# A change to a kernel

A Trainium2 kernel in Tile for eight cores. Each change is traced through the code before it is run; then its result is given, and at the end why.

## The inputs

From the reference program:

~~~python
D_MODEL = 1024
BATCH = 1
SEQ = 256
DEPTH = 2
N_MIXERS = 2
N_CONV_LAYERS = (DEPTH + 1) // 2
N_POOL_LAYERS = DEPTH // 2
CONV_WIDTH = 3
POOL_WINDOWS = (2, 4, 8, 16)
N_POOL_GROUPS = len(POOL_WINDOWS)
POOL_GROUP_W = D_MODEL // N_POOL_GROUPS
N_KEYS = 128
N_EXPERTS = N_KEYS * N_KEYS
PEER_HEADS = 8
PEER_TOPK = 16
D_QUERY = 256
D_HALF = D_QUERY // 2
TOK_CHUNK = 128
N_MOD = 6
EPS = 1e-6
kernel_name = "hybrid_shortconv_pool_peer_adaln"
_drawn_inputs = setup_float32
def setup_float32(seed: int = 0) -> dict:
    key = jax.random.key(0)
    ks = jax.random.split(key, 20)
    D = D_MODEL
    nrm = lambda k, shape, s: jax.random.normal(k, shape, jnp.float32) * s
    inv = D ** -0.5
    return {
        "x": nrm(ks[0], (BATCH, SEQ, D), 1.0),
        "c": nrm(ks[1], (BATCH, D), 1.0),
        "norm1_g": 1.0 + nrm(ks[2], (DEPTH, D), 0.05),
        "norm2_g": 1.0 + nrm(ks[3], (DEPTH, D), 0.05),
        "w_mod": nrm(ks[4], (DEPTH, D, N_MOD * D), 0.5 * inv),
        "b_mod": nrm(ks[5], (DEPTH, N_MOD * D), 0.02),
        "conv_w_in": nrm(ks[6], (N_CONV_LAYERS, D, 3 * D), inv),
        "conv_w": nrm(ks[7], (N_CONV_LAYERS, CONV_WIDTH, D), CONV_WIDTH ** -0.5),
        "conv_w_out": nrm(ks[8], (N_CONV_LAYERS, D, D), inv),
        "pool_w_in": nrm(ks[9], (N_POOL_LAYERS, D, D), inv),
        "pool_w_grp": nrm(ks[10], (N_POOL_LAYERS, N_POOL_GROUPS, POOL_GROUP_W, POOL_GROUP_W), POOL_GROUP_W ** -0.5),
        "pool_scale": 1.0 + nrm(ks[11], (N_POOL_LAYERS, D), 0.1),
        "pool_w_out": nrm(ks[12], (N_POOL_LAYERS, D, D), inv),
        "peer_w_q": nrm(ks[13], (DEPTH, D, PEER_HEADS * D_QUERY), inv),
        "peer_k1": nrm(ks[14], (DEPTH, N_KEYS, D_HALF), D_HALF ** -0.5),
        "peer_k2": nrm(ks[15], (DEPTH, N_KEYS, D_HALF), D_HALF ** -0.5),
        "peer_u": nrm(ks[16], (DEPTH, N_EXPERTS, D), inv),
        "peer_v": nrm(ks[17], (DEPTH, N_EXPERTS, D), 0.5),
        "final_g": 1.0 + nrm(ks[18], (D,), 0.05),
    }
def setup_float32(seed=0):
    import zlib
    import numpy as np
    out = dict(_drawn_inputs(seed))
    spreads = {}
    factors = {}
    for name, (base, spread) in spreads.items():
        noise = np.random.default_rng([zlib.crc32(name.encode()), seed]).standard_normal(out[name].shape)
        drawn = base * np.exp(spread * noise) if base else spread * noise
        out[name] = __import__('jax').numpy.asarray(drawn.astype(out[name].dtype))
    for name, factor in factors.items():
        out[name] = (out[name] * factor).astype(out[name].dtype)
    return out
def setup_inputs():
    return {k: jnp.asarray(v).astype(jnp.bfloat16) for k, v in setup_float32(0).items()}
~~~

## The kernel

This version passes the check below. Lines that stand in the diff are not repeated here, as marked.

~~~python
import contextlib
import numpy as np
import concourse.bass as bass
from concourse import mybir
BF = mybir.dt.bfloat16
F32 = mybir.dt.float32
I32 = mybir.dt.int32
ACT = mybir.ActivationFunctionType
OP = mybir.AluOpType
AX = mybir.AxisListType
ENG = mybir.EngineType
GROUPS = [list(range(8))]
ALL = ("core_a", "core_b", "hbm")
EPS = 1e-6
WINDOWS = (2, 4, 8, 16)
IN_FLIGHT = 4
BLOCKS = ((0, 2, 16), (2, 8, 5), (8, 16, 1))
NCAND = sum((hi - lo) * n for lo, hi, n in BLOCKS)
def input_shard_spec():
    return {
        "conv_w": (None, None, ALL),
        "conv_w_out": (None, None, ALL),
        "pool_w_in": (None, None, ALL),
        "pool_w_out": (None, None, ALL),
        "peer_w_q": (None, None, ALL),
        "peer_u": (None, ALL, None),
        "peer_v": (None, ALL, None),
    }
def kernel(tc, ins, outs):
    nc = tc.nc
    out = outs[0]
    pid = nc.sync.partition_id()
    cnt = np.zeros((8, 128, 260), np.float32)
    for r in range(8):
        g = r // 2
        cnt[r, :, 0:256] = 1.0 / np.minimum(np.arange(256) + 1, WINDOWS[g])
        for s in range(4):
            cnt[r, :, 256 + s] = 1.0 if s <= g else 0.0
    cnt_dram = nc.inline_tensor(cnt, name="pool_cnt")
    with contextlib.ExitStack() as es:
        W = es.enter_context(tc.sbuf_pool(name="w", bufs=1))
        PU = es.enter_context(tc.psum_pool(name="pu", bufs=2))
# ... lines 43 to 49 stand in the diff
        def dep(a, b):
            tc.add_manual_dep(a.ins, b.ins.name, mybir.DependencyInfo(mybir.DependencyClass.Sync, mybir.DependencyReason.DATA), reason="throttle")
        def load(dst, src, after=None):
            i = nc.sync.dma_start(out=dst, in_=src)
            if len(loads) >= IN_FLIGHT:
                dep(i, loads[-IN_FLIGHT])
            if after is not None:
# ... lines 57 to 62 stand in the diff
        xin = T([128, 2, 1024], BF, "xin", tag="grecv0")
        x_src = ins["x"][0, :, :].rearrange("(i p) d -> p i d", p=128)
        wm_src = [ins["w_mod"][l, :, :].rearrange("(k p) n -> p k n", p=128) for l in range(2)]
        wma = T([128, 8, 256], BF, "wma", tag="wp")
# ... lines 67 to 73 stand in the diff
        nc.scalar.dma_start(out=rowb[32:40, :], in_=ins["final_g"][:].rearrange("(k p) -> k p", p=128))
        nc.scalar.dma_start(out=rowb[40:48, :], in_=ins["pool_scale"][:, :].rearrange("o (k p) -> (o k) p", p=128))
        nc.scalar.dma_start(out=rowb[48:51, :], in_=ins["conv_w"][0, :, :])
        ident = T([128, 128], BF, "ident")
        nc.gpsimd.memset(ident[:], 1.0)
        nc.gpsimd.affine_select(out=ident[:], in_=ident[:], compare_op=OP.is_equal, fill=0.0, base=0,
                                pattern=[[-1, 128]], channel_multiplier=1)
        ones = T([128, 128], BF, "ones")
        nc.vector.memset(ones[:], 1.0)
        iota_r = T([128, 128, 8], BF, "iota_r")
        nc.gpsimd.iota(iota_r[:], pattern=[[1, 128], [0, 8]], base=0, channel_multiplier=0, allow_small_or_imprecise_dtypes=True)
        idx_n = T([128, 2, 128], I32, "idx_n")
        nc.gpsimd.iota(idx_n[:], pattern=[[0, 2], [1, 128]], base=0, channel_multiplier=0)
        idx_c = T([128, NCAND], I32, "idx_c")
        off = 0
        for lo, hi, n in BLOCKS:
            m = (hi - lo) * n
            nc.gpsimd.iota(idx_c[:, off:off + m].rearrange("p (a b) -> p a b", b=n), pattern=[[16, hi - lo], [1, n]], base=16 * lo, channel_multiplier=0)
            off += m
        iota16 = T([128, 16], I32, "iota16")
        nc.gpsimd.iota(iota16[:], pattern=[[1, 16]], base=0, channel_multiplier=0)
        def gather(every, mine, pattern="R p f -> S p R f"):
            with tc.collective(replica_groups=GROUPS, shared_outs=[every[:]], sems=1) as cc:
                (recv,) = cc.sems
                inc = cc.remote_dma_broadcast_einops(every[:], mine[:], remote_sem=recv, repeat=pattern)
                cc.wait_inc(recv, inc, acquire=[every[:]])
        def alltoall(dst, src, pattern="R p S f -> S p R f"):
            with tc.collective(replica_groups=GROUPS, shared_outs=[dst[:]], sems=1) as cc:
                (recv,) = cc.sems
                inc = cc.remote_dma_broadcast_einops(dst[:], src[:], remote_sem=recv, rearrange=pattern)
                cc.wait_inc(recv, inc, acquire=[dst[:]])
        def rsqrt(dst, src, name):
            n = src.shape[-1]
            ms = T([128, n], F32, f"ms_{name}", tag=f"ms{n}")
            t = T([128, n], F32, f"nt_{name}", tag=f"nt{n}")
            nc.vector.tensor_scalar(ms[:], src, 1.0 / 1024, EPS, op0=OP.mult, op1=OP.add)
            yi = dst.bitcast(I32)
            nc.vector.tensor_scalar(yi, ms[:].bitcast(I32), 1, 0x7fffffff, op0=OP.logical_shift_right, op1=OP.bitwise_xor)
            nc.vector.tensor_scalar(yi, yi, 0x5f3759df - 0x7fffffff, None, op0=OP.add)
            for _ in range(2):
                nc.vector.tensor_tensor(t[:], dst, dst, OP.mult)
                nc.vector.scalar_tensor_tensor(t[:], t[:], -0.5, ms[:], op0=OP.mult, op1=OP.mult)
                nc.vector.scalar_tensor_tensor(dst, t[:], 1.5, dst, op0=OP.add, op1=OP.mult)
        pca = PS.tile([128, 104], BF, name="pca", tag="s")
        nc.tensor.transpose(pca[:], rowa[:], ident[0:104, 0:104])
        ca = T([128, 104], F32, "ca")
        nc.vector.tensor_copy(ca[:], pca[:])
        th = T([128, 8], F32, "th")
        nc.scalar.activation(th[:], ca[:, 96:104], ACT.Tanh, scale=0.5)
        nc.vector.tensor_scalar(th[:], th[:], 0.5, 0.5, op0=OP.mult, op1=OP.add)
        cact = T([128, 8], BF, "cact")
        nc.vector.tensor_tensor(cact[:], th[:], ca[:, 96:104], OP.mult)
        def gemv(wm, n, name):
            ps = PS.tile([128, n], F32, name="pmod", tag="s")
            for j in range(n):
# ... lines 129 to 138 stand in the diff
        rst = T([128, 2], F32, "rst")
        nc.scalar.activation(junk[:, 0, :], xin[:, 0, :], ACT.Square, accum_out=ssum[:, 0:1])
        nc.vector.scalar_tensor_tensor(junk[:, 1, :], xin[:, 1, :], 1.0, xin[:, 1, :], op0=OP.mult, op1=OP.mult, accum_out=ssum[:, 1:2])
# ... lines 142 to 152 stand in the diff
        load(xown_in[:], ins["x"][0, bass.ds(pid * 32, 32), :])
# ... lines 154 to 166 stand in the diff
        scale_col(A0[:], ma[:, 8:16], 0)
        h0 = T([128, 8, 256], BF, "h0", tag="grecv1")
        for q in range(2):
            pt = PT.tile([128, 4, 256], BF, name="pt", tag="pt")
            for k in range(4):
                for i in range(2):
                    nc.tensor.transpose(pt[:, k, i * 128:(i + 1) * 128], xn[:, i, (4 * q + k) * 128:(4 * q + k + 1) * 128], ident[:])
            for k in range(4):
                kk = 4 * q + k
                if k % 2 == 0:
                    nc.vector.tensor_scalar(h0[:, kk, :], pt[:, k, :], A0[:, kk:kk + 1], ma[:, kk:kk + 1], op0=OP.mult, op1=OP.add)
                else:
                    nc.scalar.activation(h0[:, kk, :], pt[:, k, :], ACT.Identity, scale=A0[:, kk:kk + 1], bias=ma[:, kk:kk + 1])
        pb = PU.tile([128, 256], F32, name="pb", tag="u")
        pcu = PU.tile([128, 2, 256], F32, name="pcu", tag="u")
        for q, dst in ((1, pcu[:, 0, :]), (2, pcu[:, 1, :]), (0, pb[:])):
            for k in range(8):
                nc.tensor.matmul(dst, cwin[:, q, k, :], h0[:, k, :], start=k == 0, stop=k == 7)
        cg = T([128, 256], F32, "cg", tag="f0")
        nc.scalar.copy(cg[:], pcu[:, 0, :])
        v = T([128, 272], F32, "v", tag="f1")
        nc.vector.memset(v[:, 0:2], 0.0)
        nc.vector.tensor_tensor(v[:, 2:258], cg[:], pcu[:, 1, :], OP.mult)
        cv = T([128, 272], F32, "cv", tag="f2")
        nc.vector.tensor_scalar(cv[:, 0:256], v[:, 0:256], cb[:, 48:49], None, op0=OP.mult)
        nc.vector.scalar_tensor_tensor(cv[:, 0:256], v[:, 1:257], cb[:, 49:50], cv[:, 0:256], op0=OP.mult, op1=OP.add)
        nc.vector.scalar_tensor_tensor(cv[:, 0:256], v[:, 2:258], cb[:, 50:51], cv[:, 0:256], op0=OP.mult, op1=OP.add)
        gs = T([128, 256], BF, "gs")
        nc.vector.tensor_tensor(gs[:], cv[:, 0:256], pb[:], OP.mult)
        ga = T([128, 8, 256], BF, "ga", tag="gsend1")
        gather(ga, gs)
        px = PS.tile([128, 8, 32], BF, name="px", tag="s")
        for k in range(8):
# ... lines 200 to 206 stand in the diff
            n = x.shape[-1]
# ... lines 208 to 214 stand in the diff
            ys = T([128, 8, 32], BF, f"ys{l}", tag="ys")
# ... lines 216 to 221 stand in the diff
            nc.gpsimd.tensor_tensor(xa[:], xr[:], bc(a, 32), OP.mult)
            sq = T([128, 8, 32], BF, "sq")
            nc.scalar.activation(sq[:], xr[:], ACT.Square)
            ps = PS.tile([128, 32], F32, name="pn", tag="s")
            for k in range(8):
                nc.tensor.matmul(ps[:], ones[:], sq[:, k, :], start=k == 0, stop=k == 7)
            r = T([128, 32], F32, "rstd")
            rsqrt(r[:], ps[:], "n")
            rb = r[:].unsqueeze(1).to_broadcast([128, 8, 32])
            if b is None:
                nc.vector.tensor_tensor(dst, xa[:], rb, OP.mult)
            else:
                nc.vector.tensor_tensor(xa[:], xa[:], rb, OP.mult)
                nc.vector.tensor_tensor(dst, xa[:], bc(b, 32), OP.add)
        mb = T([128, 32], F32, "mb")
# ... lines 237 to 469 stand in the diff
        wins = [T([128, 272], F32, f"win{s}", tag=f"f{s % 2}") for s in range(2)]
        up = T([128, 272], F32, "up", tag="f2")
        for t in (up, *wins):
            nc.gpsimd.memset(t[:, 0:16], 0.0)
        nc.vector.tensor_copy(up[:, 16:272], pup[:])
        src = up
        for s in range(4):
            dst = wins[s % 2]
            n = 1 << s
            nc.vector.scalar_tensor_tensor(dst[:, 16:272], src[:, 16 - n:272 - n], cnt_sb[:, 256 + s:257 + s], src[:, 16:272], op0=OP.mult, op1=OP.add)
            src = dst
        nc.vector.tensor_tensor(src[:, 16:272], src[:, 16:272], cnt_sb[:, 0:256], OP.mult)
        pooled = T([128, 256], BF, "pooled", tag="gs")
# ... lines 483 to 490 stand in the diff
        for k in range(8):
            j, b = k // 2, k % 2
            nc.tensor.transpose(pf[32 * j:32 * j + 32, b * 128:(b + 1) * 128], fin[:, k, :], ident[:])
        fo = T([128, 256], BF, "fo", tag="gs")
        nc.vector.tensor_copy(fo[:], pf[:])
        fall = T([128, 8, 256], BF, "fall", tag="hT")
        gather(fall, fo)
        for j in range(4):
            eng = nc.sync if j % 2 == 0 else nc.scalar
            eng.dma_start(out=out[0, :, j * 256:(j + 1) * 256].rearrange("(r t) f -> t r f", r=8), in_=fall[32 * j:32 * j + 32])
~~~

## The check

Each version is built for the chip and then run in the instruction-level simulator with its race detector on. The run must end, and the outputs must be finite and agree with the reference within bounds. A version can fail by a data race, a semaphore race, a deadlock, NaN or inf, wrong values, a read of memory that it has not written, or a refusal by the build. The simulator fills memory that was never written with NaN and refuses most reads of bytes that still belong to an earlier tile. Tile gives a tile its slot at its first write; tiles of one tag take their slots in the order in which the code first writes them, while other ready work may be reordered; a deadlock over slots is found when the kernel is built. The race detector takes semaphore waits and drains, with what follows from them, as order. Queue order serves between TensorE's matmuls and transposes, except in the row-tile case below; on another engine it does not order a compute instruction's write after an earlier compute instruction's read, whatever the distance. It also counts as data races, when nothing orders them, two engines on one PSUM bank and 32-partition quadrant, reads included; two matmuls from different row tiles of one tiling mode into one bank and quadrant; and two Pool instructions in which different Q7 cores both read or both write the same 16 partitions, the cores being counted from each operand's start partition. A wait on an engine's compute instruction covers its earlier compute instructions. Most reads of SBUF or PSUM bytes last written under another tensor's name are refused, padding included.

## Change 1, to the kernel above

~~~diff
--- before.py
+++ after.py
@@ -43,7 +43,7 @@
         PT = es.enter_context(tc.psum_pool(name="pt", bufs=2))
         PV = es.enter_context(tc.psum_pool(name="pv", bufs=2))
         PS = es.enter_context(tc.psum_pool(name="ps", bufs=2))
-        es.enter_context(tc.manual_schedule(engines={ENG.SP}))
+        es.enter_context(tc.manual_schedule())
         def T(shape, dt, name, tag=None, bufs=1):
             return W.tile(shape, dt, name=name, tag=tag or name, bufs=bufs)
         loads = []
@@ -57,6 +57,9 @@
                 dep(i, after)
             loads.append(i)
             return i
+        warm = T([128, 1], F32, "warm")
+        nc.vector.memset(warm[:], 0.0)
+        nc.scalar.activation(warm[:], warm[:], ACT.Gelu)
         rowa = T([104, 128], BF, "rowa")
         nc.scalar.dma_start(out=rowa[96:104, :], in_=ins["c"][:, :].rearrange("o (k p) -> (o k) p", p=128))
         nc.scalar.dma_start(out=rowa[0:96, :], in_=ins["b_mod"][:, :].rearrange("l (k p) -> (l k) p", p=128))
@@ -67,7 +70,7 @@
         load(xin[:, 0, :], x_src[:, 0, :])
         load(xin[:, 1, :], x_src[:, 1, :])
         for k in range(0, 8, 4):
-            load(wma[:, k:k + 4, :], wm_src[0][:, k:k + 4, bass.ds(pid * 256, 256)])
+            wma_in = load(wma[:, k:k + 4, :], wm_src[0][:, k:k + 4, bass.ds(pid * 256, 256)])
         rowb = T([51, 128], BF, "rowb")
         nc.scalar.dma_start(out=rowb[0:16, :], in_=ins["norm1_g"][:, :].rearrange("l (k p) -> (l k) p", p=128))
         nc.scalar.dma_start(out=rowb[16:32, :], in_=ins["norm2_g"][:, :].rearrange("l (k p) -> (l k) p", p=128))
@@ -129,10 +132,10 @@
                 for k in range(8):
                     nc.tensor.matmul(ps[:, j:j + 1], wm[:, k, j * 128:(j + 1) * 128], cact[:, k:k + 1], start=k == 0, stop=k == 7)
             mine = T([128, n], F32, f"mm_{name}")
-            i = nc.vector.tensor_copy(mine[:], ps[:])
+            nc.vector.tensor_copy(mine[:], ps[:])
             every = T([128, 8, n], F32, f"me_{name}")
             gather(every, mine)
-            return every, i
+            return every
         ssum = T([128, 2], F32, "ssum")
         xn = T([128, 2, 1024], BF, "xn", tag="gsend0")
         junk = T([128, 2, 1024], BF, "junk", tag="hT")
@@ -142,11 +145,11 @@
         rsqrt(rst[:], ssum[:], "x")
         nc.scalar.activation(xn[:, 0, :], xin[:, 0, :], ACT.Copy, scale=rst[:, 0:1])
         nc.vector.tensor_scalar(xn[:, 1, :], xin[:, 1, :], rst[:, 1:2], None, op0=OP.mult)
-        mod0a, gate0 = gemv(wma, 2, "0a")
+        mod0a = gemv(wma, 2, "0a")
         cwin = T([128, 3, 8, 128], BF, "cwin", tag="act")
         cw_src = ins["conv_w_in"][0, :, :].rearrange("(k p) n -> p k n", p=128)
         for n, q in enumerate((1, 2, 0)):
-            load(cwin[:, q, :, :], cw_src[:, :, bass.ds(pid * 128 + 1024 * q, 128)], after=gate0 if n == 1 else None)
+            load(cwin[:, q, :, :], cw_src[:, :, bass.ds(pid * 128 + 1024 * q, 128)], after=wma_in if n == 1 else None)
         cwo = T([128, 8, 128], BF, "cwo", tag="pwo")
         load(cwo[:], ins["conv_w_out"][0, :, :].rearrange("(k p) n -> p k n", p=128))
         xown_in = T([32, 1024], BF, "xown_in", tag="po0")
@@ -154,13 +157,48 @@
         wmb = T([128, 8, 512], BF, "wmb", tag="wm")
         for k in range(0, 8, 4):
             load(wmb[:, k:k + 4, :], wm_src[0][:, k:k + 4, bass.ds(pid * 512 + 2048, 512)])
+        def load_q(l):
+            wq = T([128, 8, 256], BF, f"wq{l}", tag="wq")
+            kin = T([128, 2, 128], BF, f"kin{l}", tag="kin")
+            src = ins["peer_w_q"][l, :, :].rearrange("(k p) n -> p k n", p=128)
+            for k in range(0, 8, 4):
+                load(wq[:, k:k + 4, :], src[:, k:k + 4, :])
+            load(kin[:, 0, :], ins["peer_k1"][l, :, :])
+            load(kin[:, 1, :], ins["peer_k2"][l, :, :])
+            return wq, kin
+        uT = [T([128, 16, 8, 128], BF, f"uT{l}") for l in range(2)]
+        vv = [None, None]
+        un = [[], []]
+        def load_u(l, n):
+            un[l].append(T([128, 1024], BF, "un", bufs=3))
+            load(un[l][n][:], ins["peer_u"][l, n * 128:(n + 1) * 128, :])
+        def load_v(l, n):
+            if n == 0:
+                vv[l] = T([128, 16, 1024], BF, f"vv{l}", tag="vv")
+            load(vv[l][:, n, :], ins["peer_v"][l, n * 128:(n + 1) * 128, :])
+        def flip(l, n, eng="act"):
+            pt = PT.tile([128, 8, 128], BF, name="pt", tag="pt")
+            for k in range(8):
+                nc.tensor.transpose(pt[:, k, :], un[l][n][:, k * 128:(k + 1) * 128], ident[:])
+            if eng == "act":
+                nc.scalar.copy(uT[l][:, n], pt[:])
+            else:
+                nc.vector.tensor_copy(uT[l][:, n], pt[:])
+        q0 = load_q(0)
+        for n in range(6):
+            load_u(0, n)
+        for n in range(6, 16):
+            load_u(0, n)
+            load_v(0, n - 6)
+        for n in range(10, 16):
+            load_v(0, n)
+        def scale_col(dst, m, g0):
+            nc.vector.tensor_scalar(dst, m, 1.0, None, op0=OP.add)
+            nc.vector.tensor_tensor(dst, dst, cb[:, g0:g0 + 8], OP.mult)
         pcb = PS.tile([128, 51], BF, name="pcb", tag="s")
         nc.tensor.transpose(pcb[:], rowb[:], ident[0:51, 0:51])
         cb = T([128, 51], F32, "cb")
         nc.vector.tensor_copy(cb[:], pcb[:])
-        def scale_col(dst, m, g0):
-            nc.vector.tensor_scalar(dst, m, 1.0, None, op0=OP.add)
-            nc.vector.tensor_tensor(dst, dst, cb[:, g0:g0 + 8], OP.mult)
         ma = T([128, 16], F32, "ma")
         nc.vector.tensor_tensor(ma[:], mod0a[:].rearrange("p r j -> p (r j)"), ca[:, 0:16], OP.add)
         A0 = T([128, 8], F32, "A0")
@@ -200,7 +238,7 @@
             nc.tensor.transpose(px[:, k, :], xown_in[:, k * 128:(k + 1) * 128], ident[0:32, 0:32])
         xr = T([128, 8, 32], F32, "xr")
         nc.scalar.copy(xr[:], px[:])
-        mod0b, _ = gemv(wmb, 4, "0b")
+        mod0b = gemv(wmb, 4, "0b")
         def bc(col, n):
             return col.unsqueeze(2).to_broadcast([128, 8, n])
         def add_gated(y, gate, x):
@@ -208,7 +246,7 @@
             tmp = T([128, 8, n], F32, "addg", tag=f"addg{n}")
             nc.vector.tensor_tensor(tmp[:], y, bc(gate, n), OP.mult)
             nc.vector.tensor_tensor(x, x, tmp[:], OP.add)
-        def columns_out(w, a, gate, l):
+        def columns_out(w, a, gate, l, fill=None):
             py = PU.tile([128, 256], F32, name="py", tag="u")
             for k in range(8):
                 nc.tensor.matmul(py[:], w[:, k, :], a[:, k, :], start=k == 0, stop=k == 7)
@@ -216,6 +254,8 @@
             nc.vector.tensor_copy(ys[:], py[:].rearrange("p (r t) -> p r t", r=8))
             yr = T([128, 8, 32], BF, f"yr{l}", tag="yr")
             alltoall(yr, ys)
+            if fill:
+                fill()
             add_gated(yr[:], gate, xr[:])
         def normed(dst, a, b):
             xa = T([128, 8, 32], F32, "xa")
@@ -237,233 +277,268 @@
         nc.vector.tensor_tensor(mb[:], mod0b[:].rearrange("p r j -> p (r j)"), ca[:, 16:48], OP.add)
         A02 = T([128, 8], F32, "A02")
         scale_col(A02[:], mb[:, 16:24], 16)
-        columns_out(cwo, ga, mb[:, 0:8], 0)
-        def fold_keys(l):
-            wq = T([128, 8, 256], BF, f"wq{l}", tag="wq")
-            kin = T([128, 2, 128], BF, f"kin{l}", tag="kin")
-            src = ins["peer_w_q"][l, :, :].rearrange("(k p) n -> p k n", p=128)
-            for k in range(0, 8, 4):
-                load(wq[:, k:k + 4, :], src[:, k:k + 4, :])
-            load(kin[:, 0, :], ins["peer_k1"][l, :, :])
-            load(kin[:, 1, :], ins["peer_k2"][l, :, :])
-            pk = PT.tile([128, 2, 128], BF, name="pk", tag="pt")
+        def fold_keys(l, wq, kin):
+            pk = PS.tile([128, 2, 128], BF, name="pk", tag="s")
             for s in range(2):
                 nc.tensor.transpose(pk[:, s, :], kin[:, s, :], ident[:])
             kT = T([128, 2, 128], BF, f"kT{l}", tag="kT")
             nc.scalar.copy(kT[:], pk[:])
             wp = T([128, 8, 2, 128], BF, f"wp{l}", tag="wp")
+            wqT = []
             for s in range(2):
-                wqT = T([128, 8, 128], BF, f"wqT{l}{s}", tag="wqT")
+                wqT.append(T([128, 8, 128], BF, f"wqT{l}{s}", tag=("po0", "grecv1")[s]))
                 pq = PT.tile([128, 8, 128], BF, name="pq", tag="pt")
                 for k in range(8):
                     nc.tensor.transpose(pq[:, k, :], wq[:, k, s * 128:(s + 1) * 128], ident[:])
-                nc.scalar.copy(wqT[:], pq[:])
+                nc.scalar.copy(wqT[s][:], pq[:])
+                yield wp
+            for s in range(2):
                 for h in range(2):
                     pw = PT.tile([128, 4, 128], F32, name="pw", tag="pt")
                     for k in range(4):
-                        nc.tensor.matmul(pw[:, k, :], wqT[:, 4 * h + k, :], kT[:, s, :], start=True, stop=True)
+                        nc.tensor.matmul(pw[:, k, :], wqT[s][:, 4 * h + k, :], kT[:, s, :], start=True, stop=True)
                     nc.scalar.copy(wp[:, 4 * h:4 * h + 4, s, :], pw[:])
-            return wp
-        uT = [None, None]
-        vv = [None, None]
-        def load_u(l):
-            uT[l] = T([128, 16, 8, 128], BF, f"uT{l}")
-            src = ins["peer_u"][l, :, :].rearrange("(n p) d -> p n d", p=128)
-            for n in range(16):
-                un = T([128, 1024], BF, "un", bufs=3)
-                load(un[:], src[:, n, :])
-                pt = PT.tile([128, 8, 128], BF, name="pt", tag="pt")
+                yield wp
+        class Half:
+            def __init__(self, l, i):
+                self.l, self.i = l, i
+            def R(self, shape, dt, name):
+                return T(shape, dt, f"{name}{self.l}{self.i}", tag=f"{name}{self.i}")
+            def scores(self, hT, wp):
+                self.ps = PS.tile([128, 2, 128], F32, name="sc", tag="s")
                 for k in range(8):
-                    nc.tensor.transpose(pt[:, k, :], un[:, k * 128:(k + 1) * 128], ident[:])
-                if l == 0 and n % 2 == 1:
-                    nc.vector.tensor_copy(uT[l][:, n], pt[:])
-                else:
-                    nc.scalar.copy(uT[l][:, n], pt[:])
-        def load_v(l):
-            vv[l] = T([128, 16, 1024], BF, f"vv{l}", tag="vv")
-            src = ins["peer_v"][l, :, :].rearrange("(n p) d -> p n d", p=128)
-            for n in range(16):
-                load(vv[l][:, n, :], src[:, n, :])
-        def topk(hT, wp, l, i):
-            def R(shape, dt, name):
-                return T(shape, dt, f"{name}{l}{i}", tag=f"{name}{i}")
-            ps = PS.tile([128, 2, 128], F32, name="sc", tag="s")
-            for k in range(8):
-                nc.tensor.matmul(ps[:], hT[:].rearrange("p r (j i) k -> p i (r j) k", i=2)[:, i, :, k], wp[:, k], start=k == 0, stop=k == 7)
-            sp = R([128, 2, 128], I32, "sp")
-            nc.vector.scalar_tensor_tensor(sp[:], ps[:].bitcast(I32), -128, idx_n[:], op0=OP.bitwise_and, op1=OP.bitwise_or)
-            spf = sp[:].bitcast(F32)
-            v16 = R([128, 2, 16], F32, "v16")
-            tmp = R([128, 2, 128], F32, "tmp")
-            for s in range(2):
-                nc.vector.max(v16[:, s, 0:8], spf[:, s, :])
-            for s in range(2):
-                nc.vector.match_replace(tmp[:, s, :], v16[:, s, 0:8], spf[:, s, :], -3.0e38)
-            for s in range(2):
-                nc.vector.max(v16[:, s, 8:16], tmp[:, s, :])
-            cand = R([128, NCAND], F32, "cand")
-            off = 0
-            for lo, hi, n in BLOCKS:
-                m = (hi - lo) * n
-                nc.vector.tensor_tensor(cand[:, off:off + m].rearrange("p (a b) -> p a b", b=n),
-                                        v16[:, 0, lo:hi].unsqueeze(2).to_broadcast([128, hi - lo, n]),
-                                        v16[:, 1, 0:n].unsqueeze(1).to_broadcast([128, hi - lo, n]), OP.add)
-                off += m
-            cp = R([128, NCAND], I32, "cp")
-            nc.vector.scalar_tensor_tensor(cp[:], cand[:].bitcast(I32), -256, idx_c[:], op0=OP.bitwise_and, op1=OP.bitwise_or)
-            cpf = cp[:].bitcast(F32)
-            s16 = R([128, 16], F32, "s16")
-            ctmp = R([128, NCAND], F32, "ctmp")
-            nc.vector.max(s16[:, 0:8], cpf)
-            nc.vector.match_replace(ctmp[:], s16[:, 0:8], cpf, -3.0e38)
-            nc.vector.max(s16[:, 8:16], ctmp[:])
-            dd = R([128, 16], F32, "dd")
-            nc.vector.tensor_scalar(dd[:], s16[:], s16[:, 0:1], 0.5, op0=OP.subtract, op1=OP.mult)
-            tt = R([128, 16], F32, "tt")
-            nc.scalar.activation(tt[:], dd[:], ACT.Tanh)
-            ab = R([128, 2, 16], I32, "ab")
-            nc.vector.tensor_scalar(ab[:, 0, :], s16[:].bitcast(I32), 255, 4, op0=OP.bitwise_and, op1=OP.logical_shift_right)
-            nc.vector.tensor_scalar(ab[:, 1, :], s16[:].bitcast(I32), 15, None, op0=OP.bitwise_and)
-            ii = R([128, 2, 16], I32, "ii")
-            nc.vector.tensor_scalar(ii[:], v16[:].bitcast(I32), 127, None, op0=OP.bitwise_and)
-            idx = R([128, 2, 16], BF, "idx")
-            nc.vector.tensor_copy(idx[:], ii[:])
-            oh = R([128, 2, 16, 16], BF, "oh")
-            for s in range(2):
-                nc.vector.tensor_tensor(oh[:, s], ab[:, s, :].unsqueeze(2).to_broadcast([128, 16, 16]), iota16[:].unsqueeze(1).to_broadcast([128, 16, 16]), OP.is_equal)
-                nc.vector.tensor_tensor(oh[:, s], oh[:, s], idx[:, s, :].unsqueeze(1).to_broadcast([128, 16, 16]), OP.mult)
-            pk = R([128, 16, 3], BF, "pk")
-            den = R([128, 16], F32, "den")
-            nc.vector.tensor_scalar(den[:], tt[:], -1.0, 1.0, op0=OP.mult, op1=OP.add)
-            nc.vector.reciprocal(den[:], den[:])
-            with nc.allow_low_precision("indices up to 127 are exact in bf16"):
-                nc.vector.tensor_reduce(pk[:].rearrange("p k q -> p q k")[:, 0:2, :], oh[:], AX.X, OP.add)
-            ex = R([128, 16], F32, "ex")
-            zz = R([128, 1], F32, "zz")
-            nc.vector.scalar_tensor_tensor(ex[:], tt[:], 1.0, den[:], op0=OP.add, op1=OP.mult, accum_out=zz[:])
-            nc.vector.reciprocal(zz[:], zz[:])
-            nc.vector.tensor_scalar(pk[:, :, 2], ex[:], zz[:, 0:1], None, op0=OP.mult)
-            tk = R([16, 8, 16, 3], BF, "tk")
-            with tc.collective(replica_groups=GROUPS, shared_outs=[tk[:]], sems=1) as cc:
-                (recv,) = cc.sems
-                inc = cc.remote_dma_broadcast_einops(tk[:], pk[:], remote_sem=recv, rearrange="R (S j) k q -> S j R k q")
-                cc.wait_inc(recv, inc, acquire=[tk[:]])
-            return tk
-        def gates(tk, l, i):
-            pl = PS.tile([128, 3, 16], F32, name="pl", tag="s")
-            for q in range(3):
-                nc.tensor.matmul(pl[:, q, :], tk[:, :, :, q].rearrange("j h k -> j (h k)"), ident[0:16, 0:16], start=True, stop=True)
-            sel = T([128, 3, 16], BF, "sel", tag=f"sel{i}")
-            nc.vector.tensor_copy(sel[:], pl[:])
-            gsend = T([128, 8, 16, 16], BF, "gsend", tag=f"gsend{i}")
-            for j0 in range(0, 16, 8):
+                    nc.tensor.matmul(self.ps[:], hT[:].rearrange("p r (j i) k -> p i (r j) k", i=2)[:, self.i, :, k], wp[:, k], start=k == 0, stop=k == 7)
+            def top_keys(self):
+                R = self.R
+                sp = R([128, 2, 128], I32, "sp")
+                nc.vector.scalar_tensor_tensor(sp[:], self.ps[:].bitcast(I32), -128, idx_n[:], op0=OP.bitwise_and, op1=OP.bitwise_or)
+                spf = sp[:].bitcast(F32)
+                v16 = self.v16 = R([128, 2, 16], F32, "v16")
+                tmp = R([128, 2, 128], F32, "tmp")
+                for s in range(2):
+                    nc.vector.max(v16[:, s, 0:8], spf[:, s, :])
+                for s in range(2):
+                    nc.vector.match_replace(tmp[:, s, :], v16[:, s, 0:8], spf[:, s, :], -3.0e38)
+                for s in range(2):
+                    nc.vector.max(v16[:, s, 8:16], tmp[:, s, :])
+            def top_pairs(self):
+                R, v16 = self.R, self.v16
+                cand = R([128, NCAND], F32, "cand")
+                off = 0
+                for lo, hi, n in BLOCKS:
+                    m = (hi - lo) * n
+                    nc.vector.tensor_tensor(cand[:, off:off + m].rearrange("p (a b) -> p a b", b=n),
+                                            v16[:, 0, lo:hi].unsqueeze(2).to_broadcast([128, hi - lo, n]),
+                                            v16[:, 1, 0:n].unsqueeze(1).to_broadcast([128, hi - lo, n]), OP.add)
+                    off += m
+                cp = R([128, NCAND], I32, "cp")
+                nc.vector.scalar_tensor_tensor(cp[:], cand[:].bitcast(I32), -256, idx_c[:], op0=OP.bitwise_and, op1=OP.bitwise_or)
+                cpf = cp[:].bitcast(F32)
+                s16 = self.s16 = R([128, 16], F32, "s16")
+                ctmp = R([128, NCAND], F32, "ctmp")
+                nc.vector.max(s16[:, 0:8], cpf)
+                nc.vector.match_replace(ctmp[:], s16[:, 0:8], cpf, -3.0e38)
+                ii = R([128, 2, 16], I32, "ii")
+                nc.vector.tensor_scalar(ii[:], v16[:].bitcast(I32), 127, None, op0=OP.bitwise_and)
+                nc.vector.max(s16[:, 8:16], ctmp[:])
+                self.idx = R([128, 2, 16], BF, "idx")
+                nc.vector.tensor_copy(self.idx[:], ii[:])
+                dd = R([128, 16], F32, "dd")
+                nc.vector.tensor_scalar(dd[:], s16[:], s16[:, 0:1], 0.5, op0=OP.subtract, op1=OP.mult)
+                self.tt = R([128, 16], F32, "tt")
+                nc.scalar.activation(self.tt[:], dd[:], ACT.Tanh)
+            def choices(self):
+                R, s16, tt = self.R, self.s16, self.tt
+                ab = R([128, 2, 16], I32, "ab")
+                nc.vector.tensor_scalar(ab[:, 0, :], s16[:].bitcast(I32), 255, 4, op0=OP.bitwise_and, op1=OP.logical_shift_right)
+                nc.vector.tensor_scalar(ab[:, 1, :], s16[:].bitcast(I32), 15, None, op0=OP.bitwise_and)
+                oh = R([128, 2, 16, 16], BF, "oh")
+                for s in range(2):
+                    nc.vector.tensor_tensor(oh[:, s], ab[:, s, :].unsqueeze(2).to_broadcast([128, 16, 16]), iota16[:].unsqueeze(1).to_broadcast([128, 16, 16]), OP.is_equal)
+                den = R([128, 16], F32, "den")
+                nc.vector.tensor_scalar(den[:], tt[:], -1.0, 1.0, op0=OP.mult, op1=OP.add)
+                for s in range(2):
+                    nc.vector.tensor_tensor(oh[:, s], oh[:, s], self.idx[:, s, :].unsqueeze(1).to_broadcast([128, 16, 16]), OP.mult)
+                nc.vector.reciprocal(den[:], den[:])
+                pk = R([128, 16, 3], BF, "pk")
+                with nc.allow_low_precision("indices up to 127 are exact in bf16"):
+                    nc.vector.tensor_reduce(pk[:].rearrange("p k q -> p q k")[:, 0:2, :], oh[:], AX.X, OP.add)
+                ex = R([128, 16], F32, "ex")
+                zz = R([128, 1], F32, "zz")
+                nc.vector.scalar_tensor_tensor(ex[:], tt[:], 1.0, den[:], op0=OP.add, op1=OP.mult, accum_out=zz[:])
+                nc.vector.reciprocal(zz[:], zz[:])
+                nc.vector.tensor_scalar(pk[:, :, 2], ex[:], zz[:, 0:1], None, op0=OP.mult)
+                self.tk = R([16, 8, 16, 3], BF, "tk")
+                with tc.collective(replica_groups=GROUPS, shared_outs=[self.tk[:]], sems=1) as cc:
+                    (recv,) = cc.sems
+                    inc = cc.remote_dma_broadcast_einops(self.tk[:], pk[:], remote_sem=recv, rearrange="R (S j) k q -> S j R k q")
+                    cc.wait_inc(recv, inc, acquire=[self.tk[:]])
+            def listed(self):
+                pl = PS.tile([128, 3, 16], F32, name="pl", tag="s")
+                for q in range(3):
+                    nc.tensor.matmul(pl[:, q, :], self.tk[:, :, :, q].rearrange("j h k -> j (h k)"), ident[0:16, 0:16], start=True, stop=True)
+                self.sel = T([128, 3, 16], BF, "sel", tag=f"sel{self.i}")
+                nc.vector.tensor_copy(self.sel[:], pl[:])
+                self.gsend = T([128, 8, 16, 16], BF, "gsend", tag=f"gsend{self.i}")
+            def one_hots(self, c):
                 def cols8(q):
-                    return sel[:, q, j0:j0 + 8].unsqueeze(1).to_broadcast([128, 128, 8])
+                    return self.sel[:, q, 8 * c:8 * c + 8].unsqueeze(1).to_broadcast([128, 128, 8])
                 oa = T([128, 128, 8], BF, "oa", bufs=2)
                 ob = T([128, 128, 8], BF, "ob", bufs=2)
                 nc.vector.tensor_tensor(oa[:], iota_r[:], cols8(0), OP.is_equal)
+                nc.vector.tensor_tensor(ob[:], iota_r[:], cols8(1), OP.is_equal)
                 nc.vector.tensor_tensor(oa[:], oa[:], cols8(2), OP.mult)
-                nc.vector.tensor_tensor(ob[:], iota_r[:], cols8(1), OP.is_equal)
+                self.oab = oa, ob
+            def gates(self, c):
+                oa, ob = self.oab
                 for q in range(2):
                     pg = PT.tile([128, 4, 128], F32, name="pg", tag="pt")
                     for j in range(4):
                         nc.tensor.matmul(pg[:, j, :], ob[:, :, 4 * q + j], oa[:, :, 4 * q + j], start=True, stop=True)
-                    jj = j0 + 4 * q
-                    nc.scalar.copy(gsend[:, :, :, jj:jj + 4], pg[:].rearrange("p j (s e) -> p s e j", s=8))
-            grecv = T([128, 8, 16, 16], BF, f"grecv{l}{i}", tag=f"grecv{i}")
-            alltoall(grecv, gsend, "R p S e j -> S p R e j")
-            return grecv
-        def experts_out(act, grecv, l, i):
-            a = T([128, 16, 8, 16], BF, f"am{l}{i}", tag=f"gsend{i}")
-            av = act[:].rearrange("p e i (r j) -> p e i r j", r=8)[:, :, i]
-            gv = grecv[:].rearrange("p r e j -> p e r j")
-            for e in range(0, 16, 4):
-                nc.vector.tensor_tensor(a[:, e:e + 4], av[:, e:e + 4], gv[:, e:e + 4], OP.mult)
-            po = T([128, 8, 8, 16], BF, f"po{l}{i}", tag=f"po{i}")
-            for dh in range(2):
-                pv = PV.tile([128, 4, 8, 16], F32, name="pv", tag="pv")
-                for d in range(4):
-                    dd = 4 * dh + d
-                    for e in range(16):
-                        nc.tensor.matmul(pv[:, d], vv[l][:, e, dd * 128:(dd + 1) * 128], a[:, e], start=e == 0, stop=e == 15)
-                nc.scalar.copy(po[:, :, 4 * dh:4 * dh + 4, :], pv[:].rearrange("p d r j -> p r d j"))
-            rv = T([128, 8, 8, 16], BF, f"rv{l}{i}", tag=f"rv{i}")
-            alltoall(rv, po, "R p S k t -> S p R k t")
-            return rv
-        def collect(rv, gate, i):
-            pr = PS.tile([128, 8, 16], F32, name="pr", tag="s")
-            for r in range(8):
-                nc.tensor.matmul(pr[:], ident[:], rv[:, r], start=r == 0, stop=r == 7)
-            add_gated(pr[:], gate, xr[:].rearrange("p k (j i) -> p i k j", i=2)[:, i])
-        def peer(l, wp, a2, b2, g2, filler):
+                    jj = 8 * c + 4 * q
+                    nc.scalar.copy(self.gsend[:, :, :, jj:jj + 4], pg[:].rearrange("p j (s e) -> p s e j", s=8))
+                if c == 1:
+                    self.grecv = T([128, 8, 16, 16], BF, f"grecv{self.l}{self.i}", tag=f"grecv{self.i}")
+                    alltoall(self.grecv, self.gsend, "R p S e j -> S p R e j")
+            def gated(self, act, q):
+                if q == 0:
+                    self.a = T([128, 16, 8, 16], BF, f"am{self.l}{self.i}", tag=f"gsend{self.i}")
+                    self.po = T([128, 8, 8, 16], BF, f"po{self.l}{self.i}", tag=f"po{self.i}")
+                av = act[:].rearrange("p e i (r j) -> p e i r j", r=8)[:, :, self.i]
+                gv = self.grecv[:].rearrange("p r e j -> p e r j")
+                e = 4 * q
+                nc.vector.tensor_tensor(self.a[:, e:e + 4], av[:, e:e + 4], gv[:, e:e + 4], OP.mult)
+            def values(self, d):
+                l, i = self.l, self.i
+                if d % 4 == 0:
+                    self.pv = PV.tile([128, 4, 8, 16], F32, name="pv", tag="pv")
+                for e in range(16):
+                    nc.tensor.matmul(self.pv[:, d % 4], vv[l][:, e, d * 128:(d + 1) * 128], self.a[:, e], start=e == 0, stop=e == 15)
+                if d % 4 == 3:
+                    nc.scalar.copy(self.po[:, :, d - 3:d + 1, :], self.pv[:].rearrange("p d r j -> p r d j"))
+                if d == 7:
+                    self.rv = T([128, 8, 8, 16], BF, f"rv{l}{i}", tag=f"rv{i}")
+                    alltoall(self.rv, self.po, "R p S k t -> S p R k t")
+            def collect(self, gate):
+                pr = PS.tile([128, 8, 16], F32, name="pr", tag="s")
+                for r in range(8):
+                    nc.tensor.matmul(pr[:], ident[:], self.rv[:, r], start=r == 0, stop=r == 7)
+                add_gated(pr[:], gate, xr[:].rearrange("p k (j i) -> p i k j", i=2)[:, self.i])
+        def peer(l, wp, a2, b2, g2, flips, places, in_values, tail, before):
             hm = T([128, 32, 8], BF, f"hm{l}", tag="hm")
             normed(hm[:].rearrange("p t k -> p k t"), a2, b2)
             hT = T([128, 8, 32, 8], BF, f"hT{l}", tag="hT")
             gather(hT, hm, "R p t k -> S p R t k")
-            tk = [topk(hT, wp, l, i) for i in range(2)]
+            for f in before:
+                f()
+            h = [Half(l, i) for i in range(2)]
+            for i in range(2):
+                h[i].scores(hT, wp)
             act = T([128, 16, 2, 128], BF, f"act{l}", tag="act")
             hv = hT[:].rearrange("p r (j i) k -> p i (r j) k", i=2)
-            for e in range(0, 16, 2):
-                pu = PU.tile([128, 2, 256], F32, name="pu", tag="u")
-                for m in range(2):
-                    for k in range(8):
-                        nc.tensor.matmul(pu[:, m, :], uT[l][:, e + m, k, :], hv[:, :, :, k], start=k == 0, stop=k == 7)
-                nc.scalar.activation(act[:, e:e + 2].rearrange("p e i t -> p e (i t)"), pu[:], ACT.Gelu)
-            gr = [gates(tk[i], l, i) for i in range(2)]
-            filler()
-            rv = []
-            for i in range(2):
-                rv.append(experts_out(act, gr[i], l, i))
-            for i in range(2):
-                collect(rv[i], g2, i)
-        wp0 = fold_keys(0)
-        load_u(0)
-        load_v(0)
+            steps = [
+                h[0].top_keys, h[0].top_pairs, h[0].choices, h[1].top_keys,
+                h[0].listed, lambda: h[0].one_hots(0), lambda: h[0].gates(0), lambda: h[0].one_hots(1), lambda: h[0].gates(1),
+                h[1].top_pairs, h[1].choices, lambda: h[0].gated(act, 0), lambda: h[0].gated(act, 1), lambda: h[0].gated(act, 2), lambda: h[0].gated(act, 3),
+                h[1].listed, lambda: h[1].one_hots(0), lambda: h[1].gates(0), lambda: h[1].one_hots(1), lambda: h[1].gates(1),
+            ]
+            pu = None
+            n = 0
+            for e in range(16):
+                if e in flips:
+                    for x in flips[e]:
+                        flip(l, x)
+                if e % 2 == 0:
+                    pu = PU.tile([128, 2, 256], F32, name="pu", tag="u")
+                for k in range(8):
+                    nc.tensor.matmul(pu[:, e % 2, :], uT[l][:, e, k, :], hv[:, :, :, k], start=k == 0, stop=k == 7)
+                if e % 2 == 1:
+                    nc.scalar.activation(act[:, e - 1:e + 1].rearrange("p e i t -> p e (i t)"), pu[:], ACT.Gelu)
+                while n < len(steps) and n < len(places) and places[n] <= e:
+                    steps[n]()
+                    n += 1
+            for d in range(8):
+                while n < len(steps) and places[n] <= 16 + d:
+                    steps[n]()
+                    n += 1
+                h[0].values(d)
+            for q in range(4):
+                h[1].gated(act, q)
+            for d in range(8):
+                h[1].values(d)
+                if d == 3:
+                    h[0].collect(g2)
+                if d in in_values:
+                    in_values[d]()
+            if tail:
+                tail()
+            h[1].collect(g2)
         later = {}
-        def layer1_early():
-            wm1 = T([128, 8, 768], BF, "wm1", tag="wm")
+        def layer1_loads():
+            wm1 = later["wm1"] = T([128, 8, 768], BF, "wm1", tag="wm")
             for k in range(0, 8, 2):
                 load(wm1[:, k:k + 2, :], wm_src[1][:, k:k + 2, bass.ds(pid * 768, 768)])
-            grp = T([128, 4, 2, 256], BF, "grp", tag="wqT")
+            grp = later["grp"] = T([128, 4, 2, 256], BF, "grp")
             load(grp[:], ins["pool_w_grp"][0, :, :, :].rearrange("g (i p) o -> p g i o", p=128))
-            pwo = T([128, 8, 128], BF, "pwo")
+            pwo = later["pwo"] = T([128, 8, 128], BF, "pwo")
             load(pwo[:], ins["pool_w_out"][0, :, :].rearrange("(k p) n -> p k n", p=128))
-            pwi = T([128, 8, 128], BF, "pwi")
+            pwi = later["pwi"] = T([128, 8, 128], BF, "pwi")
             load(pwi[:], ins["pool_w_in"][0, :, :].rearrange("(k p) n -> p k n", p=128))
-            cnt_sb = T([128, 260], F32, "cnt_sb")
+            cnt_sb = later["cnt"] = T([128, 260], F32, "cnt_sb")
             load(cnt_sb[:], cnt_dram[bass.ds(pid, 1), :, :].rearrange("o p n -> (o p) n"))
+            later["q1"] = load_q(1)
+            for n in range(16):
+                load_u(1, n)
+        def layer1_mods():
+            every = gemv(later["wm1"], 6, "1")
+            m1 = later["m1"] = T([128, 48], F32, "m1")
+            nc.vector.tensor_tensor(m1[:], every[:].rearrange("p r j -> p (r j)"), ca[:, 48:96], OP.add)
+            A1 = later["A1"] = T([128, 2, 8], F32, "A1")
+            scale_col(A1[:, 0, :], m1[:, 8:16], 8)
+            scale_col(A1[:, 1, :], m1[:, 32:40], 24)
+        def layer1_fold():
+            pwo, grp = later["pwo"], later["grp"]
             for k in range(8):
-                nc.gpsimd.tensor_scalar(pwo[:, k, :], pwo[:, k, :], cb[:, 40 + k:41 + k], None, op0=OP.mult)
-            mcol = T([128, 8, 128], BF, "mcol")
+                nc.scalar.activation(pwo[:, k, :], pwo[:, k, :], ACT.Copy, scale=cb[:, 40 + k:41 + k])
+            mcol = later["mcol"] = T([128, 8, 128], BF, "mcol")
+            gT = T([128, 8, 2, 128], BF, "gT", tag="grecv0")
+            for hh in range(2):
+                pg = PT.tile([128, 8, 128], BF, name="pgt", tag="pt")
+                for x in range(8):
+                    gi, o = 4 * hh + x // 2, x % 2
+                    nc.tensor.transpose(pg[:, x, :], grp[:, gi // 2, gi % 2, o * 128:(o + 1) * 128], ident[:])
+                nc.scalar.copy(gT[:, 4 * hh:4 * hh + 4].rearrange("p a o n -> p (a o) n"), pg[:])
             for hh in range(2):
                 pm = PT.tile([128, 4, 128], F32, name="pm", tag="pt")
-                for g2 in range(2):
-                    g = 2 * hh + g2
-                    for i in range(2):
-                        pg = PS.tile([128, 2, 128], BF, name="pgt", tag="s")
-                        for o in range(2):
-                            nc.tensor.transpose(pg[:, o, :], grp[:, g, i, o * 128:(o + 1) * 128], ident[:])
-                        gT = T([128, 2, 128], BF, "gT", bufs=2)
-                        nc.scalar.copy(gT[:], pg[:])
-                        for o in range(2):
-                            nc.tensor.matmul(pm[:, 2 * g2 + i, :], gT[:, o, :], pwo[:, 2 * g + o, :], start=o == 0, stop=o == 1)
+                for x in range(4):
+                    gi = 4 * hh + x
+                    for o in range(2):
+                        nc.tensor.matmul(pm[:, x, :], gT[:, gi, o, :], pwo[:, 2 * (gi // 2) + o, :], start=o == 0, stop=o == 1)
                 nc.scalar.copy(mcol[:, 4 * hh:4 * hh + 4, :], pm[:])
-            every, _ = gemv(wm1, 6, "1")
-            m1 = T([128, 48], F32, "m1")
-            nc.vector.tensor_tensor(m1[:], every[:].rearrange("p r j -> p (r j)"), ca[:, 48:96], OP.add)
-            A1 = T([128, 2, 8], F32, "A1")
-            scale_col(A1[:, 0, :], m1[:, 8:16], 8)
-            scale_col(A1[:, 1, :], m1[:, 32:40], 24)
-            later.update(pwi=pwi, cnt=cnt_sb, mcol=mcol, m1=m1, A1=A1)
-            later["wp1"] = fold_keys(1)
-            load_u(1)
-        peer(0, wp0, A02[:], mb[:, 8:16], mb[:, 24:32], layer1_early)
-        load_v(1)
+        def layer1_keys():
+            for wp in fold_keys(1, *later["q1"]):
+                later["wp1"] = wp
+        def conv_fill():
+            for x in fold_keys(0, *q0):
+                later["wp0"] = x
+            flip(0, 0)
+            flip(0, 1)
+        columns_out(cwo, ga, mb[:, 0:8], 0, fill=conv_fill)
+        layer1_loads()
+        peer(0, later["wp0"], A02[:], mb[:, 8:16], mb[:, 24:32],
+             flips={e: [e + 4] for e in range(0, 12)},
+             places=[0, 0, 1, 2, 6, 6, 8, 8, 10, 10, 11, 13, 13, 13, 15, 16, 16, 17, 18, 19],
+             in_values={1: layer1_mods, 5: layer1_fold}, tail=layer1_keys,
+             before=[lambda: flip(0, 2), lambda: flip(0, 3)])
+        for n in range(16):
+            load_v(1, n)
         m1, A1, cnt_sb = later["m1"], later["A1"], later["cnt"]
         h1 = T([128, 32, 8], BF, "h1", tag="hm")
         normed(h1[:].rearrange("p t k -> p k t"), A1[:, 0, :], m1[:, 0:8])
         hA = T([128, 8, 32, 8], BF, "hA", tag="hT")
         gather(hA, h1, "R p t k -> S p R t k")
+        for n in range(0, 4):
+            flip(1, n)
         pup = PU.tile([128, 256], F32, name="pup", tag="u")
         for k in range(8):
             nc.tensor.matmul(pup[:], later["pwi"][:, k, :], hA[:, :, :, k], start=k == 0, stop=k == 7)
@@ -483,8 +558,13 @@
         nc.vector.tensor_tensor(pooled[:], src[:, 16:272], up[:, 16:272], OP.subtract)
         pa = T([128, 8, 256], BF, "pa", tag="gsend1")
         gather(pa, pooled)
-        columns_out(later["mcol"], pa, m1[:, 16:24], 1)
-        peer(1, later["wp1"], A1[:, 1, :], m1[:, 24:32], m1[:, 40:48], lambda: None)
+        for n in range(4, 8):
+            flip(1, n)
+        columns_out(later["mcol"], pa, m1[:, 16:24], 1, fill=lambda: [flip(1, n) for n in (8, 9)])
+        peer(1, later["wp1"], A1[:, 1, :], m1[:, 24:32], m1[:, 40:48],
+             flips={e: [e + 12] for e in range(0, 4)},
+             places=[0, 0, 1, 4, 6, 6, 9, 9, 11, 11, 13, 15, 15, 15, 15, 17, 17, 19, 19, 21],
+             in_values={}, tail=None, before=[lambda: flip(1, 10), lambda: flip(1, 11)])
         fin = T([128, 8, 32], BF, "fin")
         normed(fin[:], cb[:, 32:40], None)
         pf = PS.tile([128, 256], BF, name="pf", tag="s")
~~~

### Trace

1. Hunks in order.
- `manual_schedule(engines={ENG.SP})` becomes `manual_schedule()`: queues take the code's order.
- New `warm` [128,1] with a Gelu activation.
- `wma_in` replaces `gate0` as the gate of cwin's second load; `gemv` returns one value.
- `load_q`, `load_u`, `load_v` and `flip` are defined early. All layer 0 loads are issued early on SP; tag `un` keeps bufs=3.
- `columns_out` gets `fill`.
- `fold_keys` becomes a generator. `wqT` moves to tags `po0` and `grecv1`, and `pk` moves to PS.
- `topk`, `gates`, `experts_out` and `collect` become `Half` methods, interleaved by `places`.
- `layer1_early` is split into loads, mods, fold and keys. `grp` gets its own tag, `gT` takes `grecv0`, and the pwo scaling moves from Pool to ACT.
- The layer 1 flips are spread over the pool mixer.

2. Warm-up. `nc.vector.memset(warm[:], 0.0)` writes all 128 elements before the Gelu reads them, and the result goes nowhere else. The write and read share a tile, so Tile orders them. Closed.

3. The gate. At cwin n=1, `loads` holds xin0, xin1, wma0, wma1, cwin0. `loads[-4]` is xin1 and `after` is wma1. Both edges point back to earlier loads, so no cycle arises here.

4. Can the early SP loads hang on `un`? SP order is xin, wma, cwin, cwo, xown_in, wmb, wq0, kin0, un(0,0), un(0,1), un(0,2), un(0,3), and so on. un(0,3) needs the slot of un(0,0), hence `flip(0, 0)` in `conv_fill`. Everything up to `conv_fill` reads tiles whose loads precede un(0,3): cwin for the conv, cwo for `py`, xown_in for `px`, wmb for `gemv(wmb, 4, "0b")`, and q0 for the fold. `flip(0,0)` is therefore reachable and SP moves on.

5. Middle trip. un(0,9) needs flip(0,6), run at e=2 (`e + 4`). Matmul e=9 needs flip(0,9), run at e=5. Last: un(0,15) needs flip(0,12) at e=8, and its own flip is at e=11. v(0,9..15), wm1, grp, pwo, pwi, cnt and q1 stand behind it and are read no earlier than `values(0)` or `layer1_mods`, after e=15. All sixteen flips occur: 0 and 1 in the fill, 2 and 3 in `before`, 4 to 15 in the loop.

6. Layer 1. un(1,0) waits for flip(0,13) at e=9. un(1,3) waits for flip(1,0), which stands after hA's gather. Of the loads, only un(1,4..15) and v(1,*) queue behind it. wm1, grp, pwo, q1 and cnt are ahead of it, so nothing between e=9 and flip(1,0) needs a blocked load. Flips 0–3, 4–7, 8–9, 10–11 and 12–15 cover sixteen. vv1 also waits for vv0's last readers, coded earlier. No cycle among the printed lines; the engine that issues the collectives is inside the builder and is not printed.

7. Shared tags, in first-write order.
- `po0`: xown_in (read by `px`), wqT00, po00, wqT10 in the tail, po10.
- `grecv1`: h0 (read by the conv), wqT01, grecv01, wqT11, grecv11.
- `grecv0`: xin, grecv00, gT at d=5 of half 1, grecv10.
- `gsend0`: xn, gsend00, am00, gsend10, am10.

Does any writer precede the previous tile's last reader in code order? grecv00's last read is `h[0].gated` q=3 at place 15, before gT. grecv01's last read is the four `h[1].gated` calls, before the tail. po00's send is at `h[0].values(7)`, before the tail. am00 starts at step 11, after gsend00's alltoall in step 8. None does. wqT (2048 B) equals po0's 8·8·16·2 and fits in grecv1's 4096; gT is 8·2·128·2 = 4096.

8. Space. grp keeps 4096 B (the old wqT tag was already sized by it), the two 512 B gT slots go, and warm adds one padded column. SBUF use does not grow materially. PSUM tags are unchanged, two slots in each of four pools, each tile at most 2 KiB: eight banks.

9. The step schedule. Layer 0 places are 0,0,1,2,6,6,8,8,10,10,11,13,13,13,15,16,16,17,18,19: twenty for twenty steps. `gated(act, 2)` at e=13 reads act 8..11, the last two written by the Gelu at e=11. `gated(act, 3)` at e=15 reads 12..15, and the Gelu at e=15 is coded before the while loop. Layer 1 has 15,15,15,15 for the four calls, after the same Gelu. Steps left over run at d=0..3 and d=1..5, so half 1's grecv exists before `h[1].gated`. Half 0's four `gated` calls precede `h[0].values(0)` in both layers.

10. PS rotation: sc0 and sc1 fill both slots before the steps. The next user is `pl` at step 4, after both `top_keys` calls (steps 0 and 3) have read the scores. Then come pl, pmod at d=1, pr at d=3, and pk in the tail, each read soon after its write. PU holds a pair until its Gelu; PV holds four d until its copy.

11. Could interleaving spoil accumulation? `pu[:, e % 2, :]` runs eight matmuls of one slice without a break, and the same holds for sixteen in `pv`. The Trainium skill's PSUM page says that `first_mm` clears bits of the whole bank but not data, so a finished neighbouring slice survives. Engine readers come after the tile's last matmul, and separate tiles take separate banks.

12. layer1_fold arithmetic. x=5, hh=1: gi=6, o=1, so grp[:,3,0,128:256] goes to gT[6,1]. The product for gi=6 uses pwo[2·3+o], at mcol index 6; the old index was 2·g+i = 6. The scaling `activation(pwo, pwo, ACT.Copy, scale=cb[...])` takes a [128,1] scale, which the ScalarE page of the Trainium skill allows, and it writes SBUF.

13. Names: `scale_col` closes over `cb`, assigned before its first call. `later["wp0"]` is set by the fill before `peer(0)`. `later["wp1"]`, "mcol" and "A1" are set during peer 0. wp0 takes wma's slot after gemv 0a; wp1 takes it after the scores.

14. Forecast. The riskiest new access is the prefetch into three `un` slots, whose SP waits depend on flips coded later. It closes because each flip is reached with loads ahead of the blocked one, from `conv_fill`'s `flip(0, 0)` to `flips={e: [e + 12] ...}`. Values, slots and banks also hold. A pass is expected, the remaining doubt being the fully manual order around the collectives.

Verdict before the run: it passes the check (chance of passing: 77 in 100).

### Result

The version passed the check.

## Why change 1 passed

A near version read memory that it had not written, or went out of bounds:

~~~text
concourse.bass_interp.WorkerFailure: Worker process crashed during simulation: 2 (exit code 1), 3 (exit code 1), 4 (exit code 1), 5 (exit code 1), 6 (exit code 1), 7 (exit code 1), 8 (exit code 1)
Worker 2 raised RuntimeError: Attempt to read data for sbuf tensor act0_614 (id: 104) accessed memory that's uninitialized
(The other workers' errors are in this exception's `raised`, and on stderr.)
~~~

From that version to this one (the hunks that bear on the fault; 4 others are left out):

~~~diff
--- before.py
+++ after.py
@@ -401,11 +401,12 @@
                     self.grecv = T([128, 8, 16, 16], BF, f"grecv{self.l}{self.i}", tag=f"grecv{self.i}")
                     alltoall(self.grecv, self.gsend, "R p S e j -> S p R e j")
-            def gated(self, act):
-                self.a = T([128, 16, 8, 16], BF, f"am{self.l}{self.i}", tag=f"gsend{self.i}")
+            def gated(self, act, q):
+                if q == 0:
+                    self.a = T([128, 16, 8, 16], BF, f"am{self.l}{self.i}", tag=f"gsend{self.i}")
+                    self.po = T([128, 8, 8, 16], BF, f"po{self.l}{self.i}", tag=f"po{self.i}")
                 av = act[:].rearrange("p e i (r j) -> p e i r j", r=8)[:, :, self.i]
                 gv = self.grecv[:].rearrange("p r e j -> p e r j")
-                for e in range(0, 16, 4):
-                    nc.vector.tensor_tensor(self.a[:, e:e + 4], av[:, e:e + 4], gv[:, e:e + 4], OP.mult)
-                self.po = T([128, 8, 8, 16], BF, f"po{self.l}{self.i}", tag=f"po{self.i}")
+                e = 4 * q
+                nc.vector.tensor_tensor(self.a[:, e:e + 4], av[:, e:e + 4], gv[:, e:e + 4], OP.mult)
             def values(self, d):
                 l, i = self.l, self.i
~~~

The easiest place to break was the point where half 0's gating multiplies are interleaved with the Gelu that fills `act`. Tile takes its dependences from the code's order, so a multiply coded before the Gelu of its columns is not made to wait for that Gelu and reads bytes which the Gelu has not yet written.

The Gelu writes `act[:, e - 1:e + 1]` at odd e, and it is coded before the `while n < len(steps)` loop of the same trip. Quarter q reads act 4q to 4q+3. In layer 0 the four calls sit at places 13, 13, 13 and 15. At e=13 columns 0 to 13 are written and quarters 0 to 2 need 0 to 11; at e=15 quarter 3 needs 12 to 15, just written. In layer 1 all four sit at 15.

The near version's `gated(act)` read all sixteen columns in one call; its step and place are not printed. Only `gated` reads `act`, so the message shows that a call in layer 0 reached columns which the Gelu had not yet written. That matches "sbuf tensor act0_614 ... uninitialized". The rule is from the check: never-written memory may as a rule not be read.

On a chip. No chip run of this version is shown, and a pass in the simulator leaves that open.

The trace in hindsight. The forecast was right. Step 9 decided it: it names the quarters, the Gelu trips and the place 15 calls. Step 14 instead names the `un` prefetch as riskiest, though the near version's failure lay in step 9's place. Step 7's "None does" holds, though the step never gives the place for one case: with `tag=("po0", "grecv1")[s]`, layer 0's wqT01 is first written in `conv_fill`, inside `columns_out`, after the conv has read h0. Step 6's flip ranges recount to sixteen. Step 6 left the collectives' issuing engine open; the pass settles that no deadlock occurs in this build and run.

To carry over. When a consumer is moved into a producer's loop under a fully manual schedule, compare each place number with the trip that writes the last column that call reads, in every layer's list.
